# A change to a kernel

A Trainium2 kernel in raw Bass. Each change is traced through the code before it is run; then its result is given, and at the end why.

## The inputs

From the reference program:

~~~python
D_MODEL = 1024
BATCH = 1
SEQ = 512
DEPTH = 2
N_MIXERS = 2
N_A_LAYERS = (DEPTH + 1) // 2
N_B_LAYERS = DEPTH // 2
EPS = 1e-6
HG_HEADS = 6
HG_KDIM = 128
HG_VDIM = 128
HG_CHUNK = 64
HG_F = HG_HEADS * HG_KDIM
HG_V = HG_HEADS * HG_VDIM
MLA_HEADS = 6
MLA_Q_LORA = 384
MLA_KV_LORA = 256
MLA_NOPE = 128
MLA_ROPE = 64
MLA_QK = MLA_NOPE + MLA_ROPE
MLA_VDIM = 128
ROPE_THETA = 10000.0
Q_BLOCK = 128
MEM_LEN = 256
MEM_HEADS = 4
MEM_HDIM = 64
MEM_W = MEM_HEADS * MEM_HDIM
MIX_W = 768
OUT_W = MIX_W + MEM_W
HG_IN_W = 2 * HG_F + 2 * HG_V + MEM_W
MLA_IN_W = MLA_Q_LORA + MLA_KV_LORA + MLA_ROPE + MEM_W
D_FF = 2816
CONV_W = 3
DEPTH_2 = 1
CTX_LEN = 256
GRID_W = 64
W_CONV = 512
W_FNO = 512
N_FGROUPS = 4
N_HEADS = 8
HEAD_DIM = 64
W_ATTN = N_HEADS * HEAD_DIM
WIN_H = 8
WIN_W = 16
Q_BLOCK_W = 16
K_BLOCK_W = 2 * WIN_W
N_BRANCH = 3
NEG_INF = -1e30
D_IN = 4 * W_CONV + 2 * W_FNO + 4 * W_ATTN + N_BRANCH * D_MODEL
KV_LO = 4 * W_CONV + 2 * W_FNO + W_ATTN
def setup_inputs(seed=0):
    out = dict(first_inputs(seed))
    for name, value in second_inputs(seed + 1).items():
        if name != "x":
            out[name + "_2"] = value
    return out
def setup_inputs(seed=0):
    import zlib
    import numpy as np
    out = dict(_drawn_inputs(seed))
    spreads = {}
    factors = {'mix_norm_g': 3.416,
     'ffn_norm_g': 2.847,
     'mem_norm_g': 8.0,
     'mem_q_norm_g': 8.0,
     'mem_k_norm_g': 8.0,
     'conv_b': 2.941,
     'hg_lb_logits': 2.729,
     'hg_out_norm_g': 4.768,
     'mla_qa_norm_g': 8.0,
     'mla_kva_norm_g': 8.0,
     'mla_q_norm_g': 8.0,
     'mla_k_norm_g': 8.0,
     'ctx_2': 8.0,
     'c_ctx_2': 3.944,
     'norm_g_2': 5.454,
     'b_ada_2': 8.0,
     'b_in_2': 8.0,
     'b_conv_2': 64.0,
     'rpb_2': 200.0,
     'w_br_c_2': 2.769}
    for name, (base, spread) in spreads.items():
        noise = np.random.default_rng([zlib.crc32(name.encode()), seed]).standard_normal(out[name].shape)
        drawn = base * np.exp(spread * noise) if base else spread * noise
        out[name] = __import__('jax').numpy.asarray(drawn.astype(out[name].dtype))
    for name, factor in factors.items():
        out[name] = (out[name] * factor).astype(out[name].dtype)
    return out
~~~

## The kernel

This version passes the check below. Parts that the changes do not touch are left out, as marked.

~~~python
from contextlib import ExitStack
import numpy as np
import concourse.bass as bass
from concourse import mybir
from concourse.alu_op_type import AluOpType as ALU
F32, F32R, U32, I32 = mybir.dt.float32, mybir.dt.float32r, mybir.dt.uint32, mybir.dt.int32
ACT = mybir.ActivationFunctionType
AX = mybir.AxisListType.X
P, T, D, KC = 128, 512, 1024, 8
NMEM = 256
FF = 2816
FC = FF // P
# ... lines 13 to 37 left out
S_BF = S_GF + 4
S_O2 = S_BF + 2
# ... lines 40 to 65 left out
        self.eng, self.sem, self.n = eng, sem, 0
# ... lines 67 to 70 left out
def build(nc, dr, out):
    KB = 1024
    base = 16512
    RAW, WHI, WLO, HR, XT, CONST, SCR, WORK = (base + KB * k for k in (0, 16, 32, 48, 80, 96, 106, 118))
    def at(name, off, shape, dt=F32):
# ... lines 76 to 79 left out
    hh = at("hh", HR, [P, KC, T], F32R)
    hl = at("hl", HR + 16 * KB, [P, KC, T], F32R)
    xT = at("xT", XT, [P, KC, T])
# ... lines 83 to 91 left out
    sqacc, rstd = scr[:, 0, :], scr[:, 1, :]
    tb = [scr[:, 2, :], scr[:, 3, :]]
# ... lines 94 to 138 left out
    hh2, hl2 = w("hh2", 0, [P, KC, T], F32R), w("hl2", 16, [P, KC, T], F32R)
# ... lines 140 to 150 left out
    vtmp = w("vtmp", 76, [P, 2, D])
    ctok = hr("ctok", 0, [P, 2, D])
# ... lines 153 to 167 left out
    yT = hr("yT", 0, [P, KC, T])
    ytok = hr("ytok", 16, [P, 4, D])
    ps = nc.alloc_psum_tensor("ps", [P, 8, T], F32)
    def cc(name, a=0, n=None):
        return con[:, COFF[name] + a:COFF[name] + a + (n or dict(CON)[name])]
    def vv(name, j=0, n=1):
        return vec[:, VOFF[name] + j:VOFF[name] + j + n]
# ... lines 175 to 177 left out
    mod = small[:, 64:112]
    gsc = small[:, 112:128]
    chunk_decay = small[:, 128:152]
    rtok = rcol = small[:, 152:156]
# ... lines 182 to 184 left out
    with ExitStack() as ctx:
        def sem(name):
            return ctx.enter_context(nc.semaphore(name))
        raw_ready = [sem("raw_ready0"), sem("raw_ready1")]
        hi_ready, lo_ready = sem("hi_ready"), sem("lo_ready")
        used = sem("used")
        emptied = sem("emptied")
# ... lines 192 to 194 left out
        sq_ready, sq_added, sum_ready, rstd_ready = sem("sq_ready"), sem("sq_added"), sem("sum_ready"), sem("rstd_ready")
# ... lines 196 to 198 left out
        yn_ready, hn_sq, hn_mm, hn_rstd, hn_done = (sem(n) for n in ("yn_ready", "hn_sq", "hn_mm", "hn_rstd", "hn_done"))
# ... lines 200 to 218 left out
        m_mm, m_ev, m_sq, m_rs, m_r2, m_gain, m_rp = (sem(n) for n in ("m_mm", "m_ev", "m_sq", "m_rs", "m_r2", "m_gain", "m_rp"))
        g_sc, g_mx, g_ex, g_pn, g_tp, g_pt, g_pv = (sem(n) for n in ("g_sc", "g_mx", "g_ex", "g_pn", "g_tp", "g_pt", "g_pv"))
        q_act = sem("q_act")
        ctx_in, b_in, dft_in = sem("ctx_in"), sem("b_in"), sem("dft_in")
        vt_c, vt_tr, vt_ev = sem("vt_c"), sem("vt_tr"), sem("vt_ev")
        df_mm, df_ev, df_w = sem("df_mm"), sem("df_ev"), sem("df_w")
        warm_zero = sem("warm_zero")
        first_raw = [sem(f"first_raw{q}") for q in range(3)]
# ... lines 227 to 232 stand in the diff
        Q_MEM = 0
        Q_Y1 = Q_MEM + 16
        Q_CTX = Q_Y1 + 8
        Q_H2 = Q_CTX + 8
        Q_BC = Q_H2 + 8
        Q_BA = Q_BC + 4
        Q_BF = Q_BA + 4
        Q_M2 = Q_BF + 4
# ... lines 241 to 252 left out
        def sqbuf(i):
            return sqacc if i % 2 == 0 else sqx[:]
# ... lines 255 to 261 left out
        FLAT = sum(JOBS, ())
        def place(pr, k):
            return FLAT.index((pr, k))
        def taken(pr, k):
            return sum(j not in (5, 6, 8) for _, j in FLAT[:place(pr, k) + 1])
        def finished(pr, k):
            return sum(j not in (2, 6) for _, j in FLAT[:place(pr, k) + 1])
        def chunks(n):
# ... lines 270 to 275 stand in the diff
        def _(sp):
            def load_x(q):
                sp.dma_start(xtok[:, :, 256 * q:256 * q + 256],
                             dr["x"].rearrange("a (t p) d -> p (a t) d", p=P)[:, :, 256 * q:256 * q + 256]).then_inc(x_in[q], 16)
            def load(s, src):
                if s >= 2:
                    sp.wait_ge(lo_ready, s - 1)
                wd = src.shape[1]
# ... lines 284 to 315 left out
            for tt in range(4):
                sp.wait_ge((y_scd, y_sca)[tt % 2], tt // 2 + 1)
                sp.dma_start(out[0, tt * P:(tt + 1) * P, :], ytok[:, tt, :]).then_inc(out_done, 16)
            sp.wait_ge(out_done, 64)
        @block.tensor
        def _(pe):
            mm = nc.tensor.matmul
            def three(o, wsl, asl, K, moving_w=False):
                for k in range(K):
                    for n, (a, b) in enumerate(((0, 0), (0, 1), (1, 0))):
                        l, r = (wsl(a, k), asl(b, k)) if not moving_w else (asl(b, k), wsl(a, k))
                        last = mm(o, l, r, start=(k == 0 and n == 0), stop=(k == K - 1 and n == 2))
                return last
            def wv(par, cols, width=256, off=0, n=P):
                return lambda a, k: (whi, wlo)[a][:, par, k * cols + off:k * cols + off + n]
            acts = [hh, hl]
            def hv_(k0=0):
                return lambda a, k: acts[a][:, k0 + k, :]
            def first_slot(S, q, ready=split_done, act=None, order=range(8)):
                x = act or hv_()
                pe.wait_ge(lo_ready, S + 1)
                for j, k in enumerate(order):
                    pe.wait_ge(ready, q + j + 1)
                    for b in range(2):
                        o, w_ = ps[:, 2 * (S % 2) + b, :], wv(S % 2, 256, off=b * P)
                        mm(o, w_(0, k), x(0, k), start=(j == 0), stop=False)
                        mm(o, w_(0, k), x(1, k), start=False, stop=False)
                        last = mm(o, w_(1, k), x(0, k), start=False, stop=(j == 7))
# ... lines 344 to 403 left out
                    last = nc.tensor.transpose(ps[:, 4 + n % 2, tt * P:(tt + 1) * P], xtok[:, tt, n * P:(n + 1) * P], cc("ident"))
# ... lines 405 to 415 left out
            for k in range(8):
# ... lines 417 to 419 left out
                for b in range(2):
                    o, w_ = ps[:, b, :], wv(0, 256, off=b * P)
# ... lines 422 to 427 left out
            def norm_sum(n, b=7):
                if 0 < n < 4:
# ... lines 430 to 433 left out
                    mm(ps[:, b, :], onesr[:], sql[:], start=False, stop=True).then_inc(sum_ready, 1)
                    return
                pe.wait_ge(sq_added, 8 * n + 7)
                mm(ps[:, b, :], cc("ones"), sqacc, start=True, stop=False)
                pe.wait_ge(sq_ready, 8 * n + 8)
                mm(ps[:, b, :], cc("ones"), tb[1], start=False, stop=True).then_inc(sum_ready, 1)
            def out_slots(S, q, early=False, act=None, order=range(8)):
# ... lines 441 to 449 left out
                for b in range(2):
                    three(ps[:, 2 * (s % 2) + b, :], wv(s % 2, 256, off=b * P),
                          x, 8).then_inc((half_used, used)[b], 1)
            def out_part(s, j0, j1, order, ready, q, act):
                for j in range(j0, j1):
                    k = order[j]
                    pe.wait_ge(ready, q + j + 1)
                    for b in range(2):
                        o, w_ = ps[:, 2 * (s % 2) + b, :], wv(s % 2, 256, off=b * P)
# ... lines 459 to 462 left out
            def out_rest(S, order, ready, q, act):
# ... lines 464 to 473 left out
                for b in range(2):
                    three(ps[:, 2 * (s % 2) + b, :], wv(s % 2, 256, off=b * P), act, 8).then_inc((half_used, used)[b], 1)
# ... lines 476 to 483 left out
            for k in range(8):
                if k % 2 == 0:
                    pe.wait_ge(*((first_lo, k // 2 + 4) if k < 6 else (lo_ready, 2)))
                for b in range(2):
                    o, w_ = ps[:, 2 + b, :], wv(1, 256, off=b * P)
# ... lines 489 to 497 left out
            for n in range(4):
                pe.wait_ge(ev, 8 + n - 1)
                if n == 1:
                    pe.wait_ge(rstd_ready, 1)
                for j in range(4):
                    k, mt = 2 * n + j // 2, j % 2
                    last = nc.tensor.transpose(ps[:, 5 - n % 2, j * P:(j + 1) * P], mtok[:, mt, k * P:(k + 1) * P], cc("ident"))
# ... lines 505 to 507 left out
            mm(ps[:, 4, 0:NMEM], cc("ones"), msq[:, 2, :], start=True, stop=True).then_inc(sum_ready, 1)
# ... lines 509 to 520 left out
                    last = nc.tensor.transpose(ps[:, b, c:c + P], arow[:, j // 2, j % 2 * P:j % 2 * P + P], cc("ident"))
# ... lines 522 to 544 left out
                nc.tensor.transpose(ps[:, 6, tt:tt + 1], rstdn[0:1, tt * P:(tt + 1) * P], cc("ident")[0:1, 0:1])
# ... lines 546 to 604 left out
                    last = nc.tensor.transpose(ps[:, n % 2, c * P:(c + 1) * P], hk[:, n, c * P:(c + 1) * P], cc("ident"))
# ... lines 606 to 627 left out
            def head_sum(h):
# ... lines 629 to 633 left out
                mm(ps[:, 4 + h % 2, :], cc("ones"), sqbuf(h), start=True, stop=True).then_inc(ho_sum, 1)
# ... lines 635 to 648 left out
                        last = nc.tensor.transpose(ps[:, 6, (2 * e + c) * P:(2 * e + c + 1) * P], prm0[n % 2][:, e, c * P:(c + 1) * P], cc("ident"))
# ... lines 650 to 739 left out
            def job(pr, k):
# ... lines 741 to 765 left out
                elif k < 7:
                    for a_ in range(2):
                        tt = 2 * (k - 5) + a_
# ... lines 769 to 786 left out
                        last = nc.tensor.transpose(ps[:, bank, x * P:(x + 1) * P], rstd4[:, x * P:(x + 1) * P], cc("ident"))
# ... lines 788 to 838 left out
                last = nc.tensor.transpose(ps[:, 7, tt:tt + 1], rstd2[0:1, tt * P:(tt + 1) * P], cc("ident")[0:1, 0:1])
# ... lines 840 to 853 left out
                            last = nc.tensor.transpose(ps[:, 4 + e, c * P:(c + 1) * P], prm[(n - 1) % 2][:, e, c * P:(c + 1) * P], cc("ident"))
# ... lines 855 to 876 left out
                        last = nc.tensor.transpose(ps[:, n, j * P:(j + 1) * P], ctok[:, mt, k * P:(k + 1) * P], cc("ident"))
                    last.then_inc(tr, 1)
            def ctx_sum():
                pe.wait_ge(msq_added, 16)
                mm(ps[:, 6, 0:NMEM], cc("ones"), csq[:, 2, :], start=True, stop=True).then_inc(sum_ready, 1)
            ffn(S_U1, S_D1, 1, ctx_transposes, ctx_sum)
            def kv_ctx(s, b, k0=0, k1=8):
                o, w_ = ps[:, 4 + (s + 1) % 2, b * NMEM:(b + 1) * NMEM], wv(s % 2, 256, off=b * P)
# ... lines 885 to 896 left out
                    last = nc.tensor.transpose(ps[:, 6 + n % 2, i * P:(i + 1) * P], src, cc("ident"))
# ... lines 898 to 913 left out
            for u in range(2):
# ... lines 915 to 926 left out
                three(ps[:, 2 * (s % 2) + 1, :], wv(s % 2, 256, off=P), hv_(), 8).then_inc(used, 1)
# ... lines 928 to 953 left out
            for n in range(17):
# ... lines 955 to 958 left out
                if n:
                    for e in range(2):
# ... lines 961 to 964 left out
                        for c in range(4):
                            last = nc.tensor.transpose(ps[:, 6 + e, c * P:(c + 1) * P], pr2[:, e, c * P:(c + 1) * P], cc("ident"))
                        last.then_inc(w_tp, 1)
                if n < 16:
# ... lines 969 to 973 left out
                    wt = wv(s % 2, 256, off=m % 2 * P)
                    for k in range(4 * (n % 2), 4 * (n % 2) + 4):
                        mm(fill_bank(m), wt(0, k), hh2[:, k, :], start=(k == 0), stop=False)
                        mm(fill_bank(m), wt(0, k), hl2[:, k, :], start=False, stop=False)
                        last = mm(fill_bank(m), wt(1, k), hh2[:, k, :], start=False, stop=(k == 7))
# ... lines 979 to 989 left out
            def branch(S, q, xh, xl):
                pe.wait_ge(split_done, q + 4)
                for s in (S, S + 1):
                    pe.wait_ge(emptied, S - 1)
                    pe.wait_ge(lo_ready, s + 1)
                    for b in (2, 3, 0, 1):
                        if b == 0:
                            pe.wait_ge(emptied, S)
                        last = three(ps[:, 4 * (s - S) + b, :], wv(s % 2, 512, off=b * P),
# ... lines 999 to 1009 left out
            for n in range(8):
# ... lines 1011 to 1013 left out
                for i in range(2):
                    tt = 2 * q + i
                    last = mm(ps[:, 4 + n % 2, i * 256:(i + 1) * 256], fu[:, g, tt * P:(tt + 1) * P], dcc[:], start=True, stop=True)
# ... lines 1017 to 1029 left out
            def y_transposes(k):
                pe.wait_ge(yn_ready, k + 1)
                if 2 <= k < 6:
                    pe.wait_ge(y_ev, k - 1)
                bk = (4 if k < 6 else 0) + k % 2
                for tt in range(4):
                    last = nc.tensor.transpose(ps[:, bk, tt * P:(tt + 1) * P], yT[:, k, tt * P:(tt + 1) * P], cc("ident"))
                last.then_inc(y_tr, 1)
            pe.wait_ge(emptied, S_O2 - 1)
            first_slot(S_O2, Q_M2, order=Y2_ORDER)
            for s in (S_O2 + 1, S_O2 + 2):
                pe.wait_ge(emptied, s - 1)
                pe.wait_ge(lo_ready, s + 1)
                plain(s % 2).then_inc(used, 1)
                y_transposes(2 * (s - S_O2) - 2)
                y_transposes(2 * (s - S_O2) - 1)
# ... lines 1046 to 1064 stand in the diff
            def lo(s, i=None, wd=SLOT):
                n = s + 1 if i is None else 2 * i + (s + 1)
                pool.wait_ge(hi_ready, n)
                nc.gpsimd.tensor_tensor(wlo[:, s % 2, 0:wd], wraw[:, s % 2, 0:wd], whi[:, s % 2, 0:wd].bitcast(F32),
                                        ALU.subtract).then_inc(lo_ready, 1)
            def lo_many(s0, n, wd=SLOT):
                if n % 2:
                    lo(s0, wd=wd)
# ... lines 1073 to 1129 left out
            def bias(p):
                cb, hp = p // 4, p % 4
                off = (0, -8, -8, -16)[cb] + 16
                for e in range(2):
# ... lines 1134 to 1136 left out
                    nc.gpsimd.tensor_tensor(wbm[:, u % 4, :].rearrange("p (r c) -> p r c", c=32), wbias[:, :, 2 * hp + e, off:off + 32],
# ... lines 1138 to 1150 left out
        def _(act):
# ... lines 1152 to 1160 left out
            def conv(s, i=None, step=2):
# ... lines 1162 to 1169 left out
                A(whi[:, s % 2, 0:wd], wraw[:, s % 2, 0:wd], ACT.Copy).then_inc(hi_ready, 1)
            def conv_upto(n):
                while state["conv"] <= min(n, NS - 1):
                    conv(state["conv"])
                    state["conv"] += 1
            def hi(dst, src=None, wd=T):
                q = state["q"]
                act.wait_ge(t_ready, q + 1)
                A(dst, (src if src is not None else tb[q % 2])[:, 0:wd], ACT.Copy).then_inc(thi_ready, 1)
                state["q"] += 1
            def hi_x(g, k):
                A(hh[:, k, :], xT[:, k, :], ACT.Copy, scale=vv(g, k)).then_inc(nx_hi, 1)
            def squares(n, wait, ks=range(8)):
                for k in ks:
                    wait(k)
                    i = 8 * n + k
                    if i >= 2:
                        act.wait_ge(sq_added, i - 1)
                    A(tb[k % 2], xT[:, k, :], ACT.Square).then_inc(sq_ready, 1)
            def sum_hi(n):
                act.wait_ge(sq_added, 8 * n + 8)
                A(sqh[:], sqacc, ACT.Copy).then_inc(ns_hi, 1)
            def rnorm(i, src, dst, scale, eps):
                act.wait_ge(sum_ready, i + 1)
                link(A(dst, src, ACT.Ln, bias=eps, scale=scale))
                A(dst, dst, ACT.Exp, scale=-0.5).then_inc(rstd_ready, 1)
# ... lines 1196 to 1201 left out
            def first_piece(q):
                act.wait_ge(first_raw[q] if q < 3 else raw_ready[0], 16)
                A(whi[:, 0, 512 * q:512 * q + 512], wraw[:, 0, 512 * q:512 * q + 512], ACT.Copy).then_inc(
# ... lines 1205 to 1217 left out
            for q in range(4):
                A(whi[:, 1, 512 * q:512 * q + 512], wraw[:, 1, 512 * q:512 * q + 512], ACT.Copy).then_inc(
# ... lines 1220 to 1228 left out
            A(cspad[:, :, 0:2], vv("cc", 0, 16).rearrange("p (k c) -> p k c", c=2), ACT.Silu).then_inc(ada_cs, 1)
# ... lines 1230 to 1234 left out
            for n in range(8):
# ... lines 1236 to 1238 left out
                A(msq[:, n % 2, :], memT[:, n, :], ACT.Square).then_inc(msq_ready, 1)
# ... lines 1240 to 1252 left out
            def hn_sq_(r, tiles):
                for j, (wait, x) in enumerate(tiles):
# ... lines 1255 to 1259 left out
                    A(sqbuf(i), x, ACT.Square).then_inc(hn_sq, 1)
# ... lines 1261 to 1284 left out
            def keys_by_token(n):
                act.wait_ge(st_tr, n + 1)
                A(hkT[:, n, 0:3, :], ps[:, n % 2, 0:3 * P].rearrange("p (c k) -> p c k", k=P), ACT.Copy).then_inc(st_ta, 1)
# ... lines 1288 to 1292 left out
            def head_square(h):
# ... lines 1294 to 1296 left out
                A(sqbuf(h), ps[:, 2 + h % 2, :], ACT.Square).then_inc(ho_sq, 1)
            def head_hi(h):
                act.wait_ge(y_t, h + 1)
                A(oh0[:, h, :], ps[:, 4 + h % 2, :], ACT.Copy).then_inc(y_hi, 1)
            def mem_hi(hp):
                act.wait_ge(e_pv, 4 * hp + 4)
                A(oh0[:, 6 + hp, :], ps[:, 7, :], ACT.Copy).then_inc(y_hi, 1)
# ... lines 1304 to 1335 left out
            def out_proj(S, n, g=None):
                conv_upto(S + 1)
                conv_upto(S + 2)
                for j in range(4):
                    conv_upto(S + j + 1)
                    for k in (2 * j, 2 * j + 1):
                        i = 8 * n + k
                        if k == 6:
                            act.wait_ge(half_taken, n // 2 + 1)
# ... lines 1345 to 1348 left out
                        act.wait_ge(sq_added, i - 1)
                        A(tb[k % 2], xT[:, k, :], ACT.Square).then_inc(sq_ready, 1)
# ... lines 1351 to 1355 left out
            def ffn_up(S, layer):
# ... lines 1357 to 1360 left out
                with act.Fori(0, 11) as i:
                    for u in range(2):
# ... lines 1363 to 1375 left out
                        A(gh[:].rearrange("p c t -> p (c t)")[:, bass.ds((2 * i + u) * T, T)], scr[:, 2 * u, :],
                          ACT.Copy).then_inc(f_hi, 1)
                state["conv"] = S + 24
            def ffn_down(S, n, g=None, between=None):
                for k in range(8):
# ... lines 1381 to 1388 left out
                    act.wait_ge(sq_added, i - 1)
                    A(tb[k % 2], xT[:, k, :], ACT.Square).then_inc(sq_ready, 1)
# ... lines 1391 to 1402 left out
            def lat_hi(c):
                A(lh[:, c - 2, :], z1[:, c, :], ACT.Copy, scale=vv("qa", c - 2) if c < 5 else vv("kva", c - 5)).then_inc(nl_hi, 1)
            def hn_square(i, x):
                act.wait_ge(hn_mm, i - 1)
                A(sqbuf(i), x, ACT.Square).then_inc(hn_sq, 1)
# ... lines 1408 to 1433 left out
            A(sqk[0:64, :], z1[0:64, 7, :], ACT.Square).then_inc(krs, 1)
# ... lines 1435 to 1437 left out
            def squares_and_weights(pr, k):
                if k < 5:
# ... lines 1440 to 1443 left out
                    A(sqt[:, k, :], x, ACT.Square).then_inc(m_sq, 1)
# ... lines 1445 to 1448 left out
            def job(pr, k):
                if k in (5, 6):
# ... lines 1451 to 1455 left out
                    for a in range(2):
                        tt = 2 * (k - 5) + a
# ... lines 1458 to 1469 left out
            for n in range(22):
# ... lines 1471 to 1489 left out
                if 1 <= n < 21:
                    nch = chunks(n - 1)
                    for e in range(2):
# ... lines 1493 to 1495 left out
                        A(ptm[:, e, 0:nch, :], ps[:, 4 + e, 0:nch * P].rearrange("p (c t) -> p c t", t=P), ACT.Copy).then_inc(g_pt, 1)
# ... lines 1497 to 1517 left out
            def ctx_squares(n0):
                for n in range(n0, n0 + 2):
# ... lines 1520 to 1522 left out
                    A(csq[:, n % 2, :], ctxT[:, n, :], ACT.Square).then_inc(msq_ready, 1)
# ... lines 1524 to 1542 left out
            def values_by_column(j):
# ... lines 1544 to 1546 left out
                for cb in range(4):
                    src = wvr[:, j, :].rearrange("p (r c) -> p r c", c=64)[:, :, KCS[cb]:KCS[cb] + 32]
                    last = A(vtmp[:, j % 2, cb * 256:(cb + 1) * 256].rearrange("p (r c) -> p r c", c=32), src, ACT.Copy)
# ... lines 1550 to 1561 left out
            for n in range(17):
                if n:
                    for e in range(2):
# ... lines 1565 to 1568 left out
                        A(ptw[:, e, :, :], ps[:, 6 + e, :].rearrange("p (c t) -> p c t", t=P), ACT.Copy).then_inc(w_pt, 1)
# ... lines 1570 to 1605 left out
            for n in range(8):
                g, q = n // 2, n % 2
                act.wait_ge(df_mm, n + 1)
                A(xc[:, 2 * q:2 * q + 2, g, :], ps[:, 4 + n % 2, :].rearrange("p (a b) -> p a b", b=256), ACT.Copy,
# ... lines 1610 to 1621 left out
            conv_upto(S_BF + 1)
            for k in Y2_ORDER:
                if k == 1:
                    conv_upto(S_O2)
                hi(hh2[:, k, :])
            conv_upto(S_O2 + 1)
            conv_upto(S_O2 + 2)
            def y_out(k):
# ... lines 1630 to 1652 stand in the diff
            V = nc.vector
            TT, TS, STT = V.tensor_tensor, V.tensor_scalar, V.scalar_tensor_tensor
            link = Chain(dve, ch_dve)
            state = {"q": 0, "pend": None}
            V.memset(tb[0], 0.0).then_inc(warm_zero, 1)
            def flush():
                if state["pend"] is None:
                    return
# ... lines 1661 to 1664 left out
            def split(emit, dh, dl, src=None, wd=T):
                q = state["q"]
                t = (src if src is not None else tb[q % 2])[:, 0:wd]
# ... lines 1668 to 1673 left out
            def add_sq(n, k):
                i = 8 * n + k
                dve.wait_ge(sq_ready, i + 1)
                if k == 7 and n not in (1, 2, 3):
                    dve.wait_ge(sq_added, i)
                    dve.sem_inc(sq_added, 1)
                elif k:
                    dve.wait_ge(sq_added, i)
                    TT(sqacc, sqacc, tb[k % 2], ALU.add).then_inc(sq_added, 1)
                    if k == 7:
                        dve.wait_ge(ns_hi, n)
                        TT(sql[:], sqacc, sqh[:].bitcast(F32), ALU.subtract).then_inc(ns_lo, 1)
                else:
                    V.tensor_copy(sqacc, tb[k % 2]).then_inc(sq_added, 1)
            def add_msq(buf, n, k):
# ... lines 1689 to 1693 left out
                else:
                    V.tensor_copy(buf[:, 2, :], buf[:, k % 2, :]).then_inc(msq_added, 1)
            def lo_x(nx, g, k):
                dve.wait_ge(nx_hi, 8 * nx + k + 1)
                STT(out=hl[:, k, :], in0=xT[:, k, :], scalar=vv(g, k), in1=hh[:, k, :].bitcast(F32),
# ... lines 1699 to 1702 left out
            for n in range(8):
                dve.wait_ge(tr, n + 1)
                V.tensor_copy(xT[:, n, :], ps[:, 4 + n % 2, :]).then_inc(ev, 1)
                if n % 2 == 0:
                    q = n // 2
                    dve.wait_ge(*((first_hi, q + 1) if q < 3 else (hi_ready, 1)))
                    a = slice(512 * q, 512 * q + 512)
# ... lines 1710 to 1713 left out
            for q in range(4):
                dve.wait_ge(*((first_hi, q + 4) if q < 3 else (hi_ready, 2)))
                a = slice(512 * q, 512 * q + 512)
                TT(wlo[:, 1, a], wraw[:, 1, a], whi[:, 1, a].bitcast(F32), ALU.subtract).then_inc(first_lo if q < 3 else lo_ready, 1)
            for n in range(8):
                add_sq(0, n)
            def empty(s):
                dve.wait_ge(used, s + 1)
            def bank(s, b):
                return ps[:, 2 * (s % 2) + b, :]
            def copy(dst, src):
                return TS(dst, src, 1.0, None, ALU.mult)
            def hn_apply(r, ops):
                dve.wait_ge(hn_rstd, r + 1)
                for n, (dst, src, g) in enumerate(ops):
                    ins = STT(out=dst, in0=src, scalar=g, in1=rst(r), op0=ALU.mult, op1=ALU.mult)
# ... lines 1730 to 1743 left out
            def ada_rows(r):
                dve.wait_ge(ada_used, 2 * r + 2)
                V.tensor_copy(arow[:, 2 * r:2 * r + 2, :].rearrange("p a b -> p (a b)"), ps[:, 6 + r % 2, :]).then_inc(ada_row, 1)
# ... lines 1747 to 1751 left out
            dve.wait_ge(rstd_ready, 1)
            take_z0(0)
            for n in range(4):
                dve.wait_ge(tr, 8 + n + 1)
                V.tensor_copy(memT[:, 2 * n:2 * n + 2, :].rearrange("p a b -> p (a b)"), ps[:, 5 - n % 2, :]).then_inc(ev, 1)
# ... lines 1757 to 1768 left out
            dve.wait_ge(rstd_ready, 2)
# ... lines 1770 to 1781 left out
            def take_mem(l):
                s = S_M + 2 * l
                empty(s)
                V.tensor_copy((km0, km1)[l][:].rearrange("p a b -> p (a b)"), bank(s, 0)).then_inc(emptied, 1)
# ... lines 1786 to 1788 left out
                V.tensor_copy((vm0, vm1)[l][:].rearrange("p a b -> p (a b)"), bank(s + 1, 0)).then_inc(emptied, 1)
# ... lines 1790 to 1797 left out
            TS(gsc, mod[:, 16:32], 1.0, None, ALU.add).then_inc(mod_ready, 1)
# ... lines 1799 to 1823 left out
            TS(hk[:], hb[:], -1.0, 1.0, ALU.mult, ALU.add).then_inc(g_dve, 1)
# ... lines 1825 to 1828 left out
            for k in range(8):
                for n0, hf in enumerate(HALVES[k > 0]):
                    dve.wait_ge(lv_mm, 2 * k + n0 + 1)
                    if k == 0:
# ... lines 1833 to 1837 left out
                        STT(out=q, in0=q, scalar=SC, in1=hb[:, 3 * hf:3 * hf + 3, :], op0=ALU.mult, op1=ALU.mult).then_inc(lv_q, 1)
# ... lines 1839 to 1848 left out
                    V.copy_predicated(dst, msk.unsqueeze(1).to_broadcast([P, 12, n, h]), src).then_inc(lv_cp, 1)
# ... lines 1850 to 1857 left out
            def keys_by_token(n):
                dve.wait_ge(st_tr, n + 1)
                V.tensor_copy(hkT[:, n, 0:3, :], ps[:, n % 2, 0:3 * P].rearrange("p (c k) -> p c k", k=P)).then_inc(st_td, 1)
# ... lines 1861 to 1872 left out
            def gated(h):
# ... lines 1874 to 1879 left out
                TT(tb[h % 2], ps[:, 2 + h % 2, :], hgate[:, h, :], ALU.mult).then_inc(ho_u, 1)
            def head_norm(h):
# ... lines 1882 to 1884 left out
                STT(out=b, in0=tb[h % 2], scalar=vv("hgo"), in1=b, op0=ALU.mult, op1=ALU.mult).then_inc(y_t, 1)
# ... lines 1886 to 1897 left out
            for n in range(9):
                if n < 8:
                    c = 2 * (n % 2)
                    dve.wait_ge(e_sc, n + 1)
                    V.tensor_reduce(nmx[:, c:c + 2], ps[:, 0:2, 0:NMEM], AX, ALU.max, negate=True).then_inc(e_mx, 1)
# ... lines 1903 to 1906 left out
                if n < 8:
                    dve.wait_ge(e_ex, 2 * n + 2)
                    V.reciprocal(rc[:, c:c + 2], sm[:, c:c + 2]).then_inc(e_rc, 1)
# ... lines 1910 to 1914 left out
                if n:
# ... lines 1916 to 1918 left out
                    V.tensor_copy(ptm0[:].rearrange("p e c t -> p (e c t)"), ps[:, 6, :]).then_inc(e_pt, 1)
# ... lines 1920 to 1924 left out
            V.tensor_copy(onesr[:], cc("ones")).then_inc(ns_ones, 1)
            def round_slot(s):
                dve.wait_ge(used, s - 1)
                dve.wait_ge(sq_ready, sq_count[s])
                dve.wait_ge(raw_ready[s % 2], 16 * (s // 2 + 1))
                V.tensor_copy(whi[:, s % 2, :], wraw[:, s % 2, :]).then_inc(hi_ready, 1)
            sq_count = {S_O0 + 5: 16, S_D0 + 17: 24, S_O1 + 5: 32, S_D1 + 17: 40}
            def out_proj(S, n, gate=None, nx=None, g=None):
# ... lines 1933 to 1936 left out
                def update(s, k):
                    x = xT[:, k, :]
                    if gate is None:
                        return TT(x, x, bank(s, k % 2), ALU.add)
                    return STT(out=x, in0=bank(s, k % 2), scalar=gate(k), in1=x, op0=ALU.mult, op1=ALU.add)
                for j in range(3):
                    empty(S + j)
                    update(S + j, 2 * j)
                    update(S + j, 2 * j + 1).then_inc(emptied, 1)
# ... lines 1946 to 1950 left out
                dve.wait_ge(half_used, n // 2 + 1)
                update(S + 3, 6).then_inc(half_taken, 1)
                use(6)
                empty(S + 3)
                update(S + 3, 7).then_inc(emptied, 1)
# ... lines 1956 to 1959 left out
            def ffn_up(S, layer):
                cw = VOFF[f"cw{layer}"]
                b0 = 22 * layer
                dve.wait_ge(rstd_ready, 2 * layer + 3)
# ... lines 1964 to 2013 left out
            def angle(j):
# ... lines 2015 to 2022 left out
                TS(r_, r_, 3.1415925, -3.1415925, ALU.min, ALU.max).then_inc(rp_d, 1)
# ... lines 2024 to 2037 left out
            def job(pr, k):
# ... lines 2039 to 2047 left out
                elif k == 2:
# ... lines 2049 to 2052 left out
                    TS(rtmp[:, 0, :], mqr[:, pr, :], vv("qnr"), None, ALU.mult).then_inc(m_gain, 1)
# ... lines 2054 to 2068 left out
            def norm(n):
# ... lines 2070 to 2072 left out
                for e in range(2):
                    x = prm[n % 2][:, e, 0:wd]
                    TS(x, x, rc[:, c + e:c + e + 1], None, ALU.mult).then_inc(g_pn, 1)
            def two_rows(pr):
                dve.wait_ge(m_rs, pr + 1)
                STT(out=root2[:], in0=root2[:].bitcast(F32), scalar=cc("odd"), in1=rstd4, op0=ALU.mult, op1=ALU.add).then_inc(m_r2, 1)
            def take_y1(j):
                q = Q_Y1 + j
                dve.wait_ge(split_done, q - 1)
                copy(tb[q % 2], ps[:, 6 + j % 2, :]).then_inc(t_ready, 1)
            def low_y1(j):
# ... lines 2084 to 2086 left out
                TT(dl, tb[q % 2], dh.bitcast(F32), ALU.subtract).then_inc(split_done, 1)
            angle(0)
            dve.wait_ge(rstd_ready, 4)
# ... lines 2090 to 2108 left out
            TS(z1[:, 7, :], z1[:, 7, :], vv("knr"), None, ALU.mult).then_inc(m_gain, 1)
            job(0, 2)
            V.tensor_copy(identr[:], cc("ident"))
# ... lines 2112 to 2121 left out
            for n in range(20):
                wd, c = chunks(n) * P, 2 * (n % 2)
                dve.wait_ge(g_sc, n + 1)
                if n < 8:
                    V.tensor_reduce(nmx[:, c:c + 2], ps[:, 0:2, 0:wd], AX, ALU.max, negate=True).then_inc(g_mx, 1)
# ... lines 2127 to 2137 left out
                if n == 0:
                    dve.wait_ge(tok_mm, 1)
                    V.tensor_copy(rtok, ps[:, 7, 0:4]).then_inc(tok_ready, 1)
# ... lines 2141 to 2156 left out
            def norm_mod(i, src, rs, ks, c, dh, dl, wd, part=None):
                dve.wait_ge(rstd_ready, i)
# ... lines 2159 to 2164 left out
            def ctx_in():
                for n in range(4):
                    dve.wait_ge(tr, 12 + n + 1)
                    V.tensor_copy(ctxT[:, 2 * n:2 * n + 2, :].rearrange("p a b -> p (a b)"), ps[:, n, :]).then_inc(ev, 1)
# ... lines 2169 to 2224 left out
            def take_o(p):
                cb, hp = p // 4, p % 4
                dve.wait_ge(w_pv, p + 1)
                V.tensor_copy(wq[:, hp, cb * P:(cb + 1) * P], ps[:, 3, 0:P]).then_inc(w_o, 1)
            for n in range(18):
# ... lines 2230 to 2233 left out
                if n < 16:
                    dve.wait_ge(w_sc, n + 1)
                    for e in range(2):
# ... lines 2237 to 2240 left out
                        V.tensor_reduce(nmx[:, u % 4:u % 4 + 1], ps[:, 4 + e, :], AX, ALU.max, negate=True).then_inc(w_mx, 1)
                    for e in range(2):
# ... lines 2243 to 2247 left out
                        TS(pr2[:, e, :], ps[:, 4 + e, :], rc[:, u % 4:u % 4 + 1], None, ALU.mult).then_inc(w_pn, 1)
# ... lines 2249 to 2282 left out
            for j in range(4):
                s = S_A + 2 * j
                p_ = atmp[:, 0, :]
                empty(s)
                link(TS(atmp[:, 1, :], bank(s, 0), bcol(B_AC + j), None, ALU.add))
                STT(out=p_, in0=bank(s, 1), scalar=bcol(B_AX + j), in1=atmp[:, 1, :], op0=ALU.add, op1=ALU.mult).then_inc(emptied, 1)
                dve.wait_ge(emptied, s + 1)
                a = acc2[:, j % 2, :]
                link(TS(a, p_, vv("wc2", 4 + j), vv("bc2", j), ALU.mult, ALU.add))
                link(STT(out=a[:, 1:T], in0=p_[:, 0:T - 1], scalar=vv("wc2", j), in1=a[:, 1:T], op0=ALU.mult, op1=ALU.add))
                link(STT(out=a[:, 0:T - 1], in0=p_[:, 1:T], scalar=vv("wc2", 8 + j), in1=a[:, 0:T - 1], op0=ALU.mult, op1=ALU.add))
                empty(s + 1)
                link(STT(out=a, in0=bank(s + 1, 0), scalar=bcol(B_AB + j), in1=a, op0=ALU.add, op1=ALU.mult))
                TS(az[:, j % 2, :], bank(s + 1, 1), bcol(B_AZ + j), None, ALU.add).then_inc(emptied, 1)
# ... lines 2297 to 2301 left out
            for s in range(S_F, S_F + 4):
                j0 = s - S_F
                empty(s)
                for b in range(2):
                    j = 2 * (j0 % 2) + b
                    last = TS((fu, fz)[j0 // 2][:, j, :], bank(s, b), bcol((B_FU, B_FZ)[j0 // 2] + j), None, ALU.add)
                last.then_inc(emptied, 1)
            dve.wait_ge(df_ev, 8)
            re, im = slice(0, P), slice(P, 2 * P)
# ... lines 2311 to 2321 left out
            for j in range(3):
                empty(S_GF + j)
                for b in range(2):
                    last = TS(sig[:, 2 * j + b, :], bank(S_GF + j, b), bcol(B_GF + 2 * j + b), None, ALU.add)
# ... lines 2326 to 2331 left out
            empty(S_GF + 3)
            for b in range(2):
                last = TS(sig[:, 6 + b, :], bank(S_GF + 3, b), bcol(B_GF + 6 + b), None, ALU.add)
            last.then_inc(emptied, 1)
            dve.wait_ge(q_act, 18)
            for s in (S_BF, S_BF + 1):
                for n, b in enumerate((2, 3, 0, 1)):
# ... lines 2339 to 2341 left out
                    else:
                        empty(s)
# ... lines 2344 to 2349 left out
                    split(lambda t: TT(t, mm_[:, k, :], sig[:, k, :], ALU.add), hh2[:, k, :], hl2[:, k, :])
            flush()
            def update(s, k):
                return STT(out=xT[:, k, :], in0=bank(s, k % 2), scalar=mod[:, 32 + 2 * k:33 + 2 * k], in1=xT[:, k, :],
                           op0=ALU.mult, op1=ALU.add)
            def y_in(k):
                TS(yT[:, k, :], xT[:, k, :], vv("fin", k), None, ALU.mult).then_inc(yn_ready, 1)
            for j in range(3):
                s = S_O2 + j
                empty(s)
                update(s, 2 * j)
                update(s, 2 * j + 1).then_inc(emptied, 1)
                dve.wait_ge(emptied, s + 1)
                y_in(2 * j)
# ... lines 2364 to 2384 stand in the diff
    return np.ascontiguousarray(wm.reshape(K, P, n, cols).transpose(2, 1, 0, 3).reshape(n, P, K * cols))
def padded(a):
    return np.concatenate([a, np.zeros((a.shape[0], P, SLOT - a.shape[2]), a.dtype)], axis=2) if a.shape[2] < SLOT else a
def paired(wm, a, b, n):
    x = wm[:, a:a + n * P].reshape(-1, n, 1, P)
    y = wm[:, b:b + n * P].reshape(-1, n, 1, P)
    return slots(np.concatenate([x, y], axis=2).reshape(-1, 2 * n * P), 8, 256)
def down(wm):
# ... lines 2393 to 2395 left out
def constants():
    c = {n: np.zeros((P, k), np.float32) for n, k in CON}
    c["ones"][:] = 1
    c["ident"][:] = np.eye(P)
# ... lines 2400 to 2419 left out
    c["e1"][:], c["e64"][:], c["e192"][:] = EPS, 64 * EPS, 192 * EPS
    return np.concatenate([c[n] for n, _ in CON], axis=1)
def layout(i):
# ... lines 2423 to 2454 left out
    v["bin"], v["bada"], v["ng2"], v["fin"] = columns(i["b_in_2"][0]), columns(i["b_ada_2"][0]), columns(i["norm_g_2"][0]), columns(i["final_g_2"])
# ... lines 2456 to 2482 left out
~~~

## The check

Each version is built for the chip and then run in the instruction-level simulator with its race detector on. The run must end, and the outputs must be finite and agree with the reference within bounds. A version can fail by a data race, a semaphore race, a deadlock, NaN or inf, wrong values, a read of memory that it has not written, or a refusal by the build. The simulator fills memory that was never written with NaN and refuses most reads of bytes that still belong to an earlier tile.

## Change 1, to the kernel above

~~~diff
--- before.py
+++ after.py
@@ -227,6 +227,7 @@
         first_hi, first_lo, g_in = sem("first_hi"), sem("first_lo"), sem("g_in")
         ns_hi, ns_lo, ns_ones = sem("ns_hi"), sem("ns_lo"), sem("ns_ones")
         half_used, half_taken = sem("half_used"), sem("half_taken")
+        q_mm, q_up = sem("q_mm"), sem("q_up")
         y_tr, y_ev, out_done = sem("y_tr"), sem("y_ev"), sem("out_done")
         br_mm, y_scd, y_sca = sem("br_mm"), sem("y_scd"), sem("y_sca")
         block = ctx.enter_context(nc.Block())
@@ -270,6 +271,8 @@
             return 2 if n < 8 else (n - 8) % 4 + 1
         def ctx_part(k):
             return scr[:, 1, NMEM * (k % 2):NMEM * (k % 2) + NMEM]
+        def quarter_bank(a, b):
+            return 2 * ((S_O2 + 3 + a) % 2) + b
         def fill_bank(m):
             return ps[:, m % 3, :]
         @block.sync
@@ -1046,19 +1049,41 @@
             s = S_O2 + 3
             pe.wait_ge(emptied, s - 1)
             pe.wait_ge(lo_ready, s + 1)
-            three(ps[:, 2 * (s % 2), :], wv(s % 2, 256), hv_(), 8).then_inc(half_used, 1)
+            def quarter(a, b, k0, k1):
+                o, w_, t = ps[:, quarter_bank(a, b), 0:256], wv(s % 2, 256, off=b * P), slice(256 * a, 256 * a + 256)
+                for k in range(k0, k1):
+                    mm(o, w_(0, k), hh[:, k, t], start=(k == 0), stop=False)
+                    mm(o, w_(0, k), hl[:, k, t], start=False, stop=False)
+                    last = mm(o, w_(1, k), hh[:, k, t], start=False, stop=(k == 7))
+                return last
+            def last_transposes(a):
+                pe.wait_ge(yn_ready, 2 * a + 8)
+                for k in range(2):
+                    for t in range(2):
+                        tt = 2 * a + t
+                        last = nc.tensor.transpose(ps[:, 6 - a, (2 * k + t) * P:(2 * k + t + 1) * P], yT[:, 6 + k, tt * P:(tt + 1) * P],
+                                                   cc("ident"))
+                last.then_inc(y_tr, 1)
+            quarter(0, 0, 0, 8).then_inc(q_mm, 1)
             y_transposes(4)
+            quarter(0, 1, 0, 8).then_inc(q_mm, 1)
             y_transposes(5)
-            three(ps[:, 2 * (s % 2) + 1, :], wv(s % 2, 256, off=P), hv_(), 8).then_inc(used, 1)
-            y_transposes(6)
-            pe.wait_ge(sq_added, 8 * 5 + 7)
+            quarter(1, 0, 0, 5)
+            last_transposes(0)
+            pe.wait_ge(sq_added, 8 * 5 + 8)
+            for t in range(2):
+                last = mm(ps[:, 7, t:t + 1], sqacc[:, t * P:(t + 1) * P], cc("ones", 0, 1), start=True, stop=True)
+            last.then_inc(sum_ready, 1)
+            quarter(1, 0, 5, 8).then_inc(q_mm, 1)
+            quarter(1, 1, 0, 8).then_inc(q_mm, 1)
             pe.wait_ge(y_ev, 6)
-            for tt in range(4):
-                mm(ps[:, 4 + tt, 0:1], sqacc[:, tt * P:(tt + 1) * P], cc("ones", 0, 1), start=True, stop=False)
-            y_transposes(7)
-            pe.wait_ge(sq_ready, 8 * 5 + 8)
-            for tt in range(4):
-                last = mm(ps[:, 4 + tt, 0:1], tb[1][:, tt * P:(tt + 1) * P], cc("ones", 0, 1), start=False, stop=True)
+            pe.wait_ge(sq_added, 8 * 5 + 9)
+            for t in range(2):
+                mm(ps[:, quarter_bank(0, t), 0:1], sqacc[:, (2 + t) * P:(3 + t) * P], cc("ones", 0, 1), start=True, stop=False)
+            last_transposes(1)
+            pe.wait_ge(sq_ready, 8 * 5 + 10)
+            for t in range(2):
+                last = mm(ps[:, quarter_bank(0, t), 0:1], tb[1][:, (2 + t) * P:(3 + t) * P], cc("ones", 0, 1), start=False, stop=True)
             last.then_inc(sum_ready, 1)
         @block.gpsimd
         def _(pool):
@@ -1630,23 +1655,35 @@
                 act.wait_ge(y_tr, k + 1)
                 A(ytok[:, :, k * P:(k + 1) * P], ps[:, (4 if k < 6 else 0) + k % 2, :].rearrange("p (a b) -> p a b", b=P),
                   ACT.Copy).then_inc(y_ev, 1)
-            for j in range(4):
+            for j in range(3):
                 conv_upto(S_O2 + j + 1)
-                if j == 3:
-                    nc.scalar.preload_act_table_set("natural_log_exp_and_others")
                 for k in (2 * j, 2 * j + 1):
-                    if k == 6:
-                        act.wait_ge(half_taken, 3)
-                    else:
-                        act.wait_ge(emptied, S_O2 + j + 1)
+                    act.wait_ge(emptied, S_O2 + j + 1)
                     act.wait_ge(sq_added, 40 + k - 1)
                     A(tb[k % 2], xT[:, k, :], ACT.Square).then_inc(sq_ready, 1)
-                    for m in {3: (0, 1), 5: (2, 3), 6: (4, 5), 7: (6,)}.get(k, ()):
+                    for m in {3: (0, 1), 5: (2, 3)}.get(k, ()):
                         y_out(m)
-            rnorm(7, ps[:, 4:8, 0], rcol, 1.0 / D, cc("e1"))
-            act.wait_ge(rstd_ready, 8)
-            act.wait_ge(y_ev, 8)
-            for tt in (1, 3):
+            conv_upto(S_O2 + 4)
+            nc.scalar.preload_act_table_set("natural_log_exp_and_others")
+            for a in range(2):
+                cols = slice(256 * a, 256 * a + 256)
+                for b in range(2):
+                    act.wait_ge(q_up, 2 * a + b + 1)
+                    act.wait_ge(sq_added, 45 + b)
+                    A(tb[b][:, cols], xT[:, 6 + b, cols], ACT.Square).then_inc(sq_ready, 1)
+                    if a == 0:
+                        y_out(4 + b)
+                if a == 0:
+                    act.wait_ge(y_tr, 7)
+                    A(ytok[:, 0:2, 6 * P:8 * P].rearrange("p t (k c) -> p t k c", c=P),
+                      ps[:, 6, :].rearrange("p (k t c) -> p t k c", t=2, c=P), ACT.Copy).then_inc(y_ev, 1)
+                    rnorm(7, ps[:, 7, 0:2], rcol[:, 0:2], 1.0 / D, cc("e1"))
+                else:
+                    q = quarter_bank(0, 0)
+                    rnorm(8, ps[:, q:q + 2, 0], rcol[:, 2:4], 1.0 / D, cc("e1"))
+                act.wait_ge(rstd_ready, 8 + a)
+                act.wait_ge(y_ev, 7 + a)
+                tt = 2 * a + 1
                 A(ytok[:, tt, :], ytok[:, tt, :], ACT.Copy, scale=rcol[:, tt:tt + 1]).then_inc(y_sca, 1)
         @block.vector
         def _(dve):
@@ -2364,21 +2401,26 @@
                 y_in(2 * j + 1)
                 add_sq(5, 2 * j)
                 add_sq(5, 2 * j + 1)
-            dve.wait_ge(half_used, 3)
-            update(S_O2 + 3, 6).then_inc(half_taken, 1)
-            dve.wait_ge(half_taken, 3)
-            y_in(6)
-            add_sq(5, 6)
-            empty(S_O2 + 3)
-            update(S_O2 + 3, 7).then_inc(emptied, 1)
-            dve.wait_ge(emptied, S_O2 + 4)
-            y_in(7)
-            add_sq(5, 7)
-            dve.wait_ge(y_tr, 8)
-            V.tensor_copy(ytok[:, :, 7 * P:8 * P], ps[:, 1, :].rearrange("p (a b) -> p a b", b=P)).then_inc(y_ev, 1)
-            dve.wait_ge(rstd_ready, 8)
-            dve.wait_ge(y_ev, 8)
-            for tt in (0, 2):
+            for a in range(2):
+                cols = slice(256 * a, 256 * a + 256)
+                for b in range(2):
+                    k, n = 6 + b, 2 * a + b
+                    dve.wait_ge(q_mm, n + 1)
+                    STT(out=xT[:, k, cols], in0=ps[:, quarter_bank(a, b), 0:256], scalar=mod[:, 32 + 2 * k:33 + 2 * k], in1=xT[:, k, cols],
+                        op0=ALU.mult, op1=ALU.add).then_inc(q_up, 1)
+                    dve.wait_ge(q_up, n + 1)
+                    TS(yT[:, k, cols], xT[:, k, cols], vv("fin", k), None, ALU.mult).then_inc(yn_ready, 1)
+                    if n < 3:
+                        dve.wait_ge(sq_ready, 46 + n + 1)
+                        dve.wait_ge(sq_added, 46 + n)
+                        TT(sqacc[:, cols], sqacc[:, cols], tb[b][:, cols], ALU.add).then_inc(sq_added, 1)
+                if a:
+                    dve.wait_ge(y_tr, 8)
+                    V.tensor_copy(ytok[:, 2:4, 6 * P:8 * P].rearrange("p t (k c) -> p t k c", c=P),
+                                  ps[:, 5, :].rearrange("p (k t c) -> p t k c", t=2, c=P)).then_inc(y_ev, 1)
+                dve.wait_ge(rstd_ready, 8 + a)
+                dve.wait_ge(y_ev, 7 + a)
+                tt = 2 * a
                 TS(ytok[:, tt, :], ytok[:, tt, :], rcol[:, tt:tt + 1], None, ALU.mult).then_inc(y_scd, 1)
 def slots(wm, K, cols):
     n = wm.shape[1] // cols
~~~

### Trace

1. The diff in order.
 - Semaphores: adds `q_mm`, `q_up`.
 - Helper: adds `quarter_bank(a, b)`.
 - PE tail: slot `S_O2 + 3` becomes four quarters of 256 tokens reading `hh`, `hl` and `whi`/`wlo`. The last transposes go to banks 6 and 5, the token sums to bank 7 and then to column 0 of `quarter_bank(0, t)`. It touches `q_mm`, `y_tr`, `sum_ready`.
 - ACT tail: loop cut to `range(3)`, then per-half squares into `tb[b][:, cols]`, `y_out(4)`, `y_out(5)`, a copy from bank 6, two `rnorm` calls, scaling of `tt = 1, 3`.
 - DVE tail: per-quarter update of `xT`, `yT`, `sqacc`, a copy from bank 5, scaling of `tt = 0, 2`.

2. Banks. The old tail placed slot `s = S_O2 + 3` at `2 * (s % 2)` and transposes 6 and 7 in banks 0 and 1; `s` is 152, even. Then `quarter_bank(0, b)` is 0, 1 and `quarter_bank(1, b)` is 2, 3. Is bank 2 free when `quarter(1, 0, 0, 5)` starts? Slot `S_O2 + 2` used bank 2. PE has passed `y_transposes(4)`, hence `yn_ready >= 5`; DVE issues `y_in(4)` only after `dve.wait_ge(emptied, s + 1)` for that slot. Closed. Banks 0 and 1 are covered by `pe.wait_ge(emptied, s - 1)`.

3. Written bits. `quarter(1, 0, 0, 5)` leaves a group open in bank 2. Between it and `quarter(1, 0, 5, 8)` the PE writes only banks 6 and 7. The Trainium skill's PSUM page says a first matmul clears bits only in its own bank and quadrants, so bank 2 keeps them. In bank 7 the second `start=True` clears bits but not column 0's data, and nothing accumulates there. The sums in banks 0 and 1 are interrupted only by transposes into bank 5. All close.

4. Counts. `yn_ready`: six from `y_in(0..5)`, then 7, 8, 9, 10; `last_transposes` waits 8 and 10. `sq_ready`: 46 after k = 5, then 47 to 50; DVE waits 47, 48, 49 and PE waits 50. `sq_added`: 46, then 47, 48, 49; PE waits 48 and 49. `y_tr`: 6, 7, 8. `y_ev`: six from `y_out`, 7 from ACT, 8 from DVE, which first waits for 7. `q_mm` and `q_up` run 1 to 4, each with one producer. No cycle appears: ACT's `rnorm(7, ...)` needs squares for a = 0 only, and PE reaches that sum without needing a = 1 updates.

5. Reuse of `tb`. ACT waits `sq_added` 45 for `tb[0]` and 46 for `tb[1]`; those are the additions of k = 4 and k = 5, the last full readers. For a = 1 the columns 256 to 511 were not touched by a = 0. Closed. Overwriting column 0 of banks 0 and 1 follows `sq_added >= 49`, which DVE reaches after the updates n = 0 and 1 that read them. Closed.

6. Moving operand. The removed lines used `hv_()`, which resolves `acts[a]` at call time. The new ones name tensors: `mm(o, w_(0, k), hh[:, k, t], ...)` and `hl[:, k, t]`. Is `hh` the input of the last projection? DVE forms it with `split(lambda t: TT(t, mm_[:, k, :], sig[:, k, :], ALU.add), hh2[:, k, :], hl2[:, k, :])`, and ACT writes `hi(hh2[:, k, :])` over `Y2_ORDER`. PE consumes it with `first_slot(S_O2, Q_M2, order=Y2_ORDER)` through the same `hv_()`. So by then `acts` has to hold `hh2` and `hl2`; the line that changes it is left out, but the printed producer names the buffers.

7. Who owns the bytes of `hh`? `hh = at("hh", HR, [P, KC, T], F32R)` is 8 * 512 * 4 = 16384 bytes at HR. `yT = hr("yT", 0, [P, KC, T])` has offset 0 in that region, so `yT[:, k, c]` lies on `hh[:, k, c]`. `hl` is at `HR + 16 * KB`, and `ytok = hr("ytok", 16, [P, 4, D])` lies on it. `hh2` is `w("hh2", 0, ...)`, in WORK. The quarters therefore read the output staging buffers, not the activations, so the values are wrong in any case.

8. Are those reads ordered with the writes? Take `quarter(0, 0, 0, 8)`. Before it, PE has run `y_transposes(3)` at most, so its largest wait is `yn_ready >= 4`. The quarter reads `hh[:, 4, 0:256]` and `hh[:, 5, 0:256]`. DVE writes those bytes in `y_in(4)` and `y_in(5)`, raising `yn_ready` to 5 and 6. Could another wait order them? `pe.wait_ge(emptied, s - 1)` covers slot `S_O2 + 1` and comes before `y_in(4)`. `lo_ready >= s + 1` concerns weights, and the printed pool subtraction does not follow `y_in(4)`. In the other direction, `y_in(4)` waits only for `emptied` of slot `S_O2 + 2`, not for `q_mm`. Nothing orders the PE reads and the DVE writes.

9. A second pair, needing no statement about weights. After `q_mm` reaches 1, DVE runs n = 0, waits `q_up >= 1` and writes `yT[:, 6, 0:256]`. PE meanwhile runs `y_transposes(4)` (waits `yn_ready >= 5`, `y_ev >= 3`) and `quarter(0, 1, 0, 8)`, which reads `hh[:, 6, 0:256]`. PE waits for `yn_ready >= 7` only inside `last_transposes(0)`, later. DVE for n = 0 does not wait for `q_mm >= 2`. Same bytes, one write, no order.

10. The `hl` side. `y_out(4)` writes `ytok[:, tt, 512:640]`, which is `hl[:, 2*tt + 1, 0:128]`. It waits for `q_up` 1 and `y_tr` 5. `quarter(0, 1, ...)`, issued after `y_transposes(4)` raised `y_tr` to 5, reads `hl[:, 1, 0:256]`. This pair is unordered too. `y_out(2)` and `y_out(3)` write columns 256 to 511 of even rows, outside the a = 0 slices, and do not clash with `quarter(0, *)`.

11. Other operands. `rcol[:, 0:2]` is written by ACT and read by both engines after `rstd_ready >= 8`. The copies rearrange `(k t c)` to `t k c` on both sides consistently, 512 elements each. The stored rows follow `y_scd` and `y_sca` per `tt`, one increment each per half. Closed.

12. Weighing. Banks, bits and counts hold. The direct use of `hh` and `hl` puts PE reads onto `yT` and `ytok` while DVE and ACT write them, with no ordering semaphore. The missing order is present on every schedule, and the detector should meet it before outputs are compared; wrong values would follow otherwise. The forecast is a data race in SBUF, first between `quarter(0, 0, ...)` and `y_in(4)` or `y_in(5)`.

Verdict before the run: it fails with a data race (chance of passing: 4 in 100).

### Result

The version read memory that it had not written, or went out of bounds.

~~~text
RuntimeError: Attempt to read data for sbuf tensor hh_52 (id: 9) accessed memory that's potentially conflicting with
  - yT_162 (line 76, 
~~~

## Trying a fix

Steps 6 and 7 found this fault. The message's `hh_52` (id 9) is the operand of `quarter`; `yT_162` is the later tensor on its bytes. Line 76 is printed beside `yT_162`, after which the message is cut. The repair must read through `acts`, as the removed `hv_()` did.

~~~diff
--- before.py
+++ after.py
@@ -1053,7 +1053,7 @@
                 o, w_, t = ps[:, quarter_bank(a, b), 0:256], wv(s % 2, 256, off=b * P), slice(256 * a, 256 * a + 256)
                 for k in range(k0, k1):
-                    mm(o, w_(0, k), hh[:, k, t], start=(k == 0), stop=False)
-                    mm(o, w_(0, k), hl[:, k, t], start=False, stop=False)
-                    last = mm(o, w_(1, k), hh[:, k, t], start=False, stop=(k == 7))
+                    mm(o, w_(0, k), acts[0][:, k, t], start=(k == 0), stop=False)
+                    mm(o, w_(0, k), acts[1][:, k, t], start=False, stop=False)
+                    last = mm(o, w_(1, k), acts[0][:, k, t], start=False, stop=(k == 7))
                 return last
             def last_transposes(a):
~~~

`acts` likely holds `hh2` and `hl2` here, as the removed `hv_()` calls required. Their bytes lie in WORK, away from `yT` and `ytok`, so the conflicting reads disappear. The patch changes no count and no space. The counts of the tail agree: `sq_ready` reaches 50, `sq_added` 49, `y_tr` and `y_ev` 8. The remaining risk is a hidden fault over left-out lines, such as the earlier use of bank 7. Chance of passing: 88 in 100.

The patched version passed the check.

The run confirms that reading through `acts` passes the whole check; the patched version was not run on a chip. The patch cures the fault, adds no wait and gives up no part of the split into quarters. That `acts` holds `hh2` and `hl2` here rests on a left-out line, as the forecast says with "likely". "The repair must read through `acts`" is too narrow: by the printed producers, naming `hh2` and `hl2` would also do.

## Why change 1 failed

The rule that decides is the check's own: the simulator refuses most reads of bytes that still belong to an earlier tile. DVE's `y_in(0)` to `y_in(3)` have written `yT` before the first quarter, so its k = 0 read already meets foreign bytes. That this read raised the error is likely. Before the change, `hv_()` kept the projection off them. A chip has no such ownership check: by the code it would multiply staged output values and return wrong numbers.

The trace in hindsight. Steps 6 and 7 found the cause; step 12 chose the wrong class. It says "the detector should meet it before outputs are compared", weighing a race only against wrong values. The ownership check was never weighed, though the check's text says the simulator "refuses most reads of bytes that still belong to an earlier tile". The missing step was to ask who last wrote the bytes of `hh[:, 0, 0:256]` before `quarter(0, 0, 0, 8)`: `y_in(0)`, already ordered through `yn_ready`. That read needs no race to fail, and k = 0 comes before the k = 4 and k = 5 that step 8 relied on.

The unordered accesses of steps 8 to 10 are real by the printed waits, but come later: those of step 8 at k = 4 and k = 5 of the first quarter, those of steps 9 and 10 in `quarter(0, 1, 0, 8)`. The patched version names neither `hh` nor `hl` in its quarters, and its pass agrees with `acts` holding other buffers by then.

Step 4 holds where it says that DVE "first waits for 7" on `y_ev`: the wait directly before its copy is `y_tr` 8, and its `y_ev` wait of 7 stands in the a = 0 pass, which precedes it.

To carry over. When a rewrite replaces an indirect operand such as `hv_()` by a named buffer, find the buffer's live producer and any tensor laid over its bytes. If the last write to those bytes before the first read is already ordered and under another name, forecast the ownership refusal, which most such reads meet, ahead of a race.
